# A change to a kernel

A Trainium2 kernel in Tile. Each change is traced through the code before it is run; then its result is given, and at the end why.

## The inputs

From the reference program:

~~~python
D_MODEL = 1024
BATCH = 1
SEQ = 256
DEPTH = 2
HEAD_DIM = 64
A_Q_HEADS = 6
A_KV_HEADS = 2
WINDOW = 128
B_HEADS = 6
MOBA_BLOCK = 256
MOBA_TOPK = 3
MOBA_Q_CHUNK = 64
C_HEADS = 12
FOX_Q_BLOCK = 128
MEM_HEADS = 4
MEM_LEN = 256
EVEN_MIX = (A_Q_HEADS + B_HEADS + MEM_HEADS) * HEAD_DIM
ODD_MIX = (C_HEADS + MEM_HEADS) * HEAD_DIM
EVEN_SPLIT = [A_Q_HEADS * HEAD_DIM, A_KV_HEADS * HEAD_DIM, A_KV_HEADS * HEAD_DIM,
              B_HEADS * HEAD_DIM, B_HEADS * HEAD_DIM, B_HEADS * HEAD_DIM,
              MEM_HEADS * HEAD_DIM, EVEN_MIX]
ODD_SPLIT = [C_HEADS * HEAD_DIM, C_HEADS * HEAD_DIM, C_HEADS * HEAD_DIM, C_HEADS,
             MEM_HEADS * HEAD_DIM, ODD_MIX]
EVEN_IN = sum(EVEN_SPLIT)
ODD_IN = sum(ODD_SPLIT)
N_ALIBI = A_Q_HEADS + B_HEADS
EPS = 1e-6
NEG = -1e30
SCALE = HEAD_DIM ** -0.5
kernel_name = 'hybrid_swa_moba_fox_memory_trunk'
_drawn_inputs = setup_inputs
def setup_inputs(seed: int = 0) -> dict:
    key = jax.random.key(seed)
    ks = jax.random.split(key, 18)
    NE = (DEPTH + 1) // 2
    NO = DEPTH // 2
    D = D_MODEL
    f32 = jnp.float32
    def w(k, shape, fan_in):
        return jax.random.normal(k, shape, f32) * fan_in ** -0.5
    def gain(k, shape):
        return 1.0 + 0.02 * jax.random.normal(k, shape, f32)
    return {
        'x': jax.random.normal(ks[0], (BATCH, SEQ, D), f32),
        'mem': jax.random.normal(ks[1], (BATCH, MEM_LEN, D), f32),
        'e_norm': gain(ks[2], (NE, D)),
        'e_w_in': w(ks[3], (NE, D, EVEN_IN), D),
        'e_qk_norm': gain(ks[4], (NE, 6, HEAD_DIM)),
        'e_sinks': 0.5 * jax.random.normal(ks[5], (NE, A_Q_HEADS), f32),
        'e_mem_norm': gain(ks[6], (NE, D)),
        'e_w_mem_kv': w(ks[7], (NE, D, 2 * MEM_HEADS * HEAD_DIM), D),
        'e_w_out': w(ks[8], (NE, EVEN_MIX, D), EVEN_MIX),
        'o_norm': gain(ks[9], (NO, D)),
        'o_w_in': w(ks[10], (NO, D, ODD_IN), D),
        'o_qk_norm': gain(ks[11], (NO, 4, HEAD_DIM)),
        'o_b_f': jax.random.uniform(ks[12], (NO, C_HEADS), f32, 1.0, 3.0),
        'o_mem_norm': gain(ks[13], (NO, D)),
        'o_w_mem_kv': w(ks[14], (NO, D, 2 * MEM_HEADS * HEAD_DIM), D),
        'o_w_out': w(ks[15], (NO, ODD_MIX, D), ODD_MIX),
    }
def setup_inputs(seed=0):
    import zlib
    import numpy as np
    out = dict(_drawn_inputs(seed))
    spreads = {}
    factors = {'e_norm': 8.0,
     'e_qk_norm': 8.0,
     'e_sinks': 59.08,
     'e_mem_norm': 8.0,
     'o_norm': 7.442,
     'o_qk_norm': 8.0,
     'o_mem_norm': 8.0}
    for name, (base, spread) in spreads.items():
        noise = np.random.default_rng([zlib.crc32(name.encode()), seed]).standard_normal(out[name].shape)
        drawn = base * np.exp(spread * noise) if base else spread * noise
        out[name] = __import__('jax').numpy.asarray(drawn.astype(out[name].dtype))
    for name, factor in factors.items():
        out[name] = (out[name] * factor).astype(out[name].dtype)
    return out
~~~

## The kernel

This version passes the check below.

~~~python
import math
from contextlib import ExitStack
import concourse.bass as bass
import concourse.tile as tile
from concourse import mybir
from concourse.masks import make_identity
from concourse._compat import with_exitstack
F32 = mybir.dt.float32
F32R = mybir.dt.float32r
AF = mybir.ActivationFunctionType
ALU = mybir.AluOpType
AX = mybir.AxisListType
PSUM = bass.MemoryType.PSUM
P = 128
D = 1024
HD = 64
EPS = 1e-6
BIG = 1e30
NKT = D // P
PIECE_KT = 2
NPIECE = NKT // PIECE_KT
W_BUFS = 4
HOIST = 400
PT_BUFS = 3
SQ_BUFS = 2
POST = 0
U_BUFS = {1: 4, 2: 6}
KL_BUFS = {1: 2, 2: 3}
FAST = ("z1", "mem1")
RAW_BUFS = 3
SLOPES = [2.0 ** (-8.0 * h / 12.0) for h in range(1, 13)]
class Chunk:
    def __init__(self, name, act, srcs, post, order=None, perm=False):
        self.name, self.act, self.srcs, self.post = name, act, srcs, post
        self.n = sum(s[2] for s in srcs)
        self.kts = order or [(2 * i, 2 * i + 1) for i in range(NPIECE)]
        self.perm = perm
        self.acc = None
@with_exitstack
def tile_hybrid_trunk(
    ctx: ExitStack,
    tc: tile.TileContext,
    x, mem, e_norm, e_w_in, e_qk_norm, e_sinks, e_mem_norm, e_w_mem_kv, e_w_out,
    o_norm, o_w_in, o_qk_norm, o_b_f, o_mem_norm, o_w_mem_kv, o_w_out, out,
):
    nc = tc.nc
    x, mem, out = x[0], mem[0], out[0]
    e_w_in, e_w_mem_kv, e_w_out = e_w_in[0], e_w_mem_kv[0], e_w_out[0]
    o_w_in, o_w_mem_kv, o_w_out = o_w_in[0], o_w_mem_kv[0], o_w_out[0]
    const = ctx.enter_context(tc.tile_pool(name="const", bufs=1))
    big = ctx.enter_context(tc.tile_pool(name="big", bufs=1))
    wp = ctx.enter_context(tc.tile_pool(name="wp", bufs=W_BUFS))
    qkp = ctx.enter_context(tc.tile_pool(name="qkp", bufs=2))
    wk = ctx.enter_context(tc.tile_pool(name="wk", bufs=2))
    st = ctx.enter_context(tc.tile_pool(name="st", bufs=3))
    ps_acc = ctx.enter_context(tc.tile_pool(name="ps_acc", bufs=2, space=PSUM))
    ps_at = ctx.enter_context(tc.tile_pool(name="ps_at", bufs=4, space=PSUM))
    nc.scalar.preload_act_table_set("natural_log_exp_and_others")
    ident = const.tile([P, P], F32, name="ident")
    make_identity(nc, ident)
    xt = big.tile([P, 2, D], F32, tag="x", name="xt")
    memt = big.tile([P, 2, D], F32, tag="zm", name="memt")
    rows_a = const.tile([P, P], F32, name="rows_a")
    rows_b = const.tile([P, P], F32, name="rows_b")
    nc.vector.memset(rows_a, 0.0)
    nc.scalar.dma_start(rows_a[0:8, :], e_norm[0].rearrange("(k p) -> k p", p=P))
    nc.vector.memset(rows_b, 0.0)
    sink = const.tile([P, 6], F32, name="sink")
    bfc = const.tile([P, 12], F32, name="bfc")
    warm = wk.tile([P, 512], F32, tag="p", name="warm", bufs=4)
    nc.vector.memset(warm, 0.0)
    def small_loads():
        for half in range(2):
            nc.gpsimd.dma_start(rows_b[0:6, half * HD:(half + 1) * HD], e_qk_norm[0])
            nc.gpsimd.dma_start(rows_b[6:10, half * HD:(half + 1) * HD], o_qk_norm[0])
        for j, v in enumerate((e_mem_norm, o_norm, o_mem_norm)):
            nc.gpsimd.dma_start(rows_b[10 + 8 * j:18 + 8 * j, :],
                                v[0].rearrange("(k p) -> k p", p=P))
        nc.gpsimd.dma_start(sink, e_sinks[0:1, :].broadcast_to([P, 6]))
        nc.gpsimd.dma_start(bfc, o_b_f[0:1, :].broadcast_to([P, 12]))
    def newconst(shape, name, value):
        tl = const.tile(shape, F32, name=name)
        nc.gpsimd.memset(tl, value)
        return tl
    ones_c = newconst([P, 1], "ones_c", 1.0)
    cs_aq = const.tile([P, 8], F32, name="cs_aq")
    cs_bq = const.tile([P, 6], F32, name="cs_bq")
    for h in range(6):
        nc.gpsimd.memset(cs_aq[:, h:h + 1], SLOPES[h] ** 2 / HD)
        nc.gpsimd.memset(cs_bq[:, h:h + 1], SLOPES[6 + h] ** 2 / HD)
    nc.gpsimd.memset(cs_aq[:, 6:8], 1.0 / HD)
    cs_one = newconst([P, 8], "cs_one", 1.0 / HD)
    gcol = const.tile([P, 34], F32, name="gcol")
    gn0 = const.tile([P, 8], F32, name="gn0")
    gq = const.tile([P, 10], F32, name="gq")
    mask_b = const.tile([P, 384], F32, name="mask_b")
    mask_a = const.tile([P, 384], F32, name="mask_a")
    mask_c = const.tile([P, 384], F32, name="mask_c")
    tri = const.tile([P, P], F32, name="tri")
    ones = const.tile([P, P], F32, name="ones")
    esel = const.tile([P, 12], F32R, name="esel")
    def causal(tl, fill):
        nc.gpsimd.affine_select(tl[:, 0:128], tl[:, 0:128], pattern=[[-1, 128]],
                                compare_op=ALU.is_ge, fill=fill, base=0, channel_multiplier=1)
        nc.gpsimd.affine_select(tl[:, 128:384], tl[:, 128:384], pattern=[[-1, 256]],
                                compare_op=ALU.is_ge, fill=fill, base=128, channel_multiplier=1)
    def build_consts():
        di = wk.tile([P, 384], mybir.dt.int32, tag="sq", bufs=SQ_BUFS, name="di")
        nc.gpsimd.iota(di[:, 0:128], pattern=[[-1, 128]], base=0, channel_multiplier=1)
        nc.gpsimd.iota(di[:, 128:384], pattern=[[-1, 256]], base=128, channel_multiplier=1)
        nc.gpsimd.tensor_copy(mask_b, di)
        causal(mask_b, BIG)
        nc.gpsimd.tensor_copy(mask_a, mask_b)
        nc.gpsimd.affine_select(mask_a[:, 128:384], mask_a[:, 128:384], pattern=[[1, 256]],
                                compare_op=ALU.is_gt, fill=BIG, base=0, channel_multiplier=-1)
        nc.gpsimd.memset(mask_c, 0.0)
        causal(mask_c, BIG)
        nc.gpsimd.memset(ones, 1.0)
        nc.gpsimd.affine_select(tri, ones, pattern=[[1, P]], compare_op=ALU.is_ge,
                                fill=0.0, base=0, channel_multiplier=-1)
        es = wk.tile([P, 4, 12], F32, tag="sq", bufs=SQ_BUFS, name="es")
        for j in range(4):
            nc.gpsimd.memset(es[:, j, :], 1.0)
            nc.gpsimd.affine_select(es[:, j, :], es[:, j, :], pattern=[[1, 12]],
                                    compare_op=ALU.is_equal, fill=0.0, base=32 * j,
                                    channel_multiplier=-1)
        esf = wk.tile([P, 12], F32, tag="ob", name="esf")
        nc.vector.tensor_reduce(esf, es.rearrange("p j h -> p h j"), axis=AX.X, op=ALU.add)
        nc.vector.tensor_copy(esel, esf)
    def build_gains(rows, dst):
        g_ps = ps_at.tile([P, 512], F32, tag="at", name="g_ps")
        nc.tensor.transpose(g_ps[:, 0:P], rows, ident)
        nc.vector.tensor_copy(dst, g_ps[:, 0:dst.shape[-1]])
    T = {}
    def rsqrt_(v, n, name):
        y = st.tile([P, n], F32, tag="rs_y", name=f"y_{name}")
        t = st.tile([P, n], F32, tag="rs_t", name=f"t_{name}")
        nc.scalar.activation(y, v, AF.Ln)
        nc.scalar.activation(y, y, AF.Exp, scale=-0.5)
        nc.vector.tensor_mul(t, y, y)
        nc.vector.scalar_tensor_tensor(t, t, -0.5, v, op0=ALU.mult, op1=ALU.mult)
        r = st.tile([P, n], F32, tag="rs_r", name=f"r_{name}")
        nc.vector.scalar_tensor_tensor(r, t, 1.5, y, op0=ALU.add, op1=ALU.mult)
        return r
    class Rms:
        def __init__(self, src, name):
            ss = st.tile([P, 2], F32, tag="ss1", name=f"ss_{name}")
            for t in range(2):
                junk = wk.tile([P, D], F32, tag="sq", bufs=SQ_BUFS, name=f"sq_{name}_{t}")
                nc.scalar.activation(junk, src[:, t, :], AF.Square, accum_out=ss[:, t:t + 1])
            self.finish(ss, name)
        def finish(self, ss, name):
            v = st.tile([P, 2], F32, tag="v1", name=f"v_{name}")
            nc.vector.tensor_scalar(v, ss, 1.0 / D, EPS, op0=ALU.mult, op1=ALU.add)
            self.ev = const.tile([P, 2], F32, name=f"ev_{name}")
            nc.vector.tensor_scalar_mul(self.ev, v, HD * EPS)
            y = rsqrt_(v, 2, name)
            self.r = const.tile([P, 2], F32, name=f"r_{name}")
            nc.vector.tensor_copy(self.r, y)
            self.nr = const.tile([P, 2], F32, name=f"nr_{name}")
            nc.vector.tensor_scalar_mul(self.nr, y, -1.0)
    def split_from(hi, lo, src):
        nc.scalar.copy(hi, src)
        nc.vector.tensor_sub(lo, src, hi.bitcast(F32))
    def pair_tiles(tag, name):
        return (big.tile([P, NKT, 256], F32R, tag=tag + "h", name=name + "_hi"),
                big.tile([P, NKT, 256], F32R, tag=tag + "l", name=name + "_lo"))
    def gain_split(hT, items):
        for k, src, g in items:
            hi = nc.scalar.activation(hT[0][:, k, :], src, AF.Copy, scale=g)
        for k, src, g in items:
            nc.vector.scalar_tensor_tensor(hT[1][:, k, :], src, g, hT[0][:, k, :].bitcast(F32),
                                           op0=ALU.mult, op1=ALU.subtract)
        return hi
    def turn(src, k0, name):
        tp = ps_at.tile([P, 2, 256], F32, tag="at", name=f"tp_{name}_{k0}")
        for t in range(2):
            for j in range(2):
                nc.tensor.transpose(tp[:, j, t * P:(t + 1) * P],
                                    src[:, t, (k0 + j) * P:(k0 + j + 1) * P], ident)
        return tp
    def turn_x0(hT, t, k0):
        tp = ps_at.tile([P, 4, P], F32, tag="at", name=f"tp_x0_{t}_{k0}")
        for j in range(4):
            nc.tensor.transpose(tp[:, j, :], xt[:, t, (k0 + j) * P:(k0 + j + 1) * P], ident)
        tt = slice(t * P, (t + 1) * P)
        return gain_split([y[:, :, tt] for y in hT],
                          [(k0 + j, tp[:, j, :], gn0[:, k0 + j:k0 + j + 1]) for j in range(4)])
    def turn_x1(hT, k0):
        tp = turn(xt, k0, "x1")
        return gain_split(hT, [(k0 + j, tp[:, j, :], gcol[:, 18 + k0 + j:19 + k0 + j])
                               for j in range(2)])
    pieces = []
    def add_chunk(c):
        for i in range(NPIECE):
            pieces.append((c, i))
    state = {"dma": 0, "prep": 0}
    raws, preps = {}, {}
    def emit_dma(i):
        c, p = pieces[i]
        k0, k1 = c.kts[p]
        raw = wp.tile([P, PIECE_KT, 512], F32, tag="raw", name=f"raw_{c.name}_{p}", bufs=RAW_BUFS)
        raws[i] = raw
        at = 0
        for w, c0, n in c.srcs:
            cols, to = slice(c0, c0 + n), slice(at, at + n)
            at += n
            if c.perm and k0 == 0:
                for hf in range(2):
                    nc.sync.dma_start(
                        raw[hf * HD:(hf + 1) * HD, :, to],
                        w[hf * 192:hf * 192 + 128, cols].rearrange("(k p) c -> p k c", p=HD))
            elif c.perm and k0 == 2:
                for hf in range(2):
                    nc.sync.dma_start(raw[hf * HD:(hf + 1) * HD, 0, to],
                                      w[hf * 192 + 128:hf * 192 + 192, cols])
                nc.sync.dma_start(raw[:, 1, to], w[3 * P:4 * P, cols])
            else:
                nc.sync.dma_start(raw[:, :, to],
                                  w[k0 * P:(k1 + 1) * P, cols].rearrange("(k p) c -> p k c", p=P))
    def emit_prep(i):
        c, p = pieces[i]
        raw = raws.pop(i)
        hi = wp.tile([P, PIECE_KT, 512], F32R, tag="whi", name=f"whi_{c.name}_{p}")
        lo = wp.tile([P, PIECE_KT, 512], F32R, tag="wlo", name=f"wlo_{c.name}_{p}")
        nc.scalar.copy(hi[:, :, :c.n], raw[:, :, :c.n])
        nc.vector.tensor_sub(lo[:, :, :c.n], raw[:, :, :c.n], hi[:, :, :c.n].bitcast(F32))
        preps[i] = (hi, lo)
    def advance(i):
        n = len(pieces)
        while state["dma"] < min(n, i + W_BUFS + RAW_BUFS - 1) and \
                state["dma"] < state["prep"] + RAW_BUFS:
            emit_dma(state["dma"])
            state["dma"] += 1
        while state["prep"] < min(n, i + W_BUFS):
            emit_prep(state["prep"])
            state["prep"] += 1
            if state["dma"] < n and state["dma"] < state["prep"] + RAW_BUFS:
                emit_dma(state["dma"])
                state["dma"] += 1
    def emit_mm(i):
        c, p = pieces[i]
        hi, lo = preps.pop(i)
        aT = c.act()
        if p == 0:
            c.acc = ps_acc.tile([P, 2, 512], F32, tag="acc", name=f"acc_{c.name}")
        ks = range(c.kts[p][0], c.kts[p][1] + 1)
        steps = [(j, k, t) for j, k in enumerate(ks) for t in range(2)]
        if p in (0, NPIECE - 1):
            steps.sort(key=lambda x: x[2])
        for j, k, t in steps:
            a_hi = aT[0][:, k, t * P:(t + 1) * P]
            a_lo = aT[1][:, k, t * P:(t + 1) * P]
            o = c.acc[:, t, :c.n]
            first = p == 0 and j == 0
            last = p == NPIECE - 1 and j == PIECE_KT - 1
            nc.tensor.matmul(o, a_hi, hi[:, j, :c.n], start=first, stop=False)
            nc.tensor.matmul(o, a_hi, lo[:, j, :c.n], start=False, stop=False)
            nc.tensor.matmul(o, a_lo, hi[:, j, :c.n], start=False, stop=last)
        if p == NPIECE - 1:
            with tc.high_priority(offset=POST):
                c.post(c.acc)
    def qk_post(acc, c0, n, cs, rms, name, blocks, perm_a=False, mid=None):
        w = n * HD
        sq = wk.tile([P, 2, 512], F32, tag="sq", bufs=SQ_BUFS, name=f"qsq_{name}")
        nc.scalar.activation(sq[:, :, :w], acc[:, :, c0:c0 + w], AF.Square)
        if mid:
            mid()
        ss = st.tile([P, 2, n], F32, tag="ss", name=f"qss_{name}")
        nc.vector.tensor_reduce(ss, sq[:, :, :w].rearrange("p t (h d) -> p t h d", d=HD),
                                axis=AX.X, op=ALU.add)
        v = st.tile([P, 2 * n], F32, tag="vv", name=f"qv_{name}")
        for t in range(2):
            nc.vector.scalar_tensor_tensor(v[:, t * n:(t + 1) * n], ss[:, t, :],
                                           rms.ev[:, t:t + 1], cs[:, :n],
                                           op0=ALU.add, op1=ALU.mult)
        r = rsqrt_(v, 2 * n, name)
        qn = wk.tile([P, 2, 512], F32, tag="sq", bufs=SQ_BUFS, name=f"qn_{name}")
        r3 = r.rearrange("p (t h) -> p t h", t=2)
        for t in range(2):
            rb = r3[:, t, :, None].broadcast_to([P, n, HD])
            src = acc[:, t, c0:c0 + w].rearrange("p (h d) -> p h d", d=HD)
            if perm_a:
                dst = qn[:, t, 0:384].rearrange("p (i f d) -> p f i d", f=2, d=HD)
                for f in range(2):
                    nc.vector.tensor_mul(dst[:, f], src[:, 3 * f:3 * f + 3, :],
                                         rb[:, 3 * f:3 * f + 3, :])
                nc.vector.tensor_mul(qn[:, t, 384:512].rearrange("p (h d) -> p h d", d=HD),
                                     src[:, 6:8, :], rb[:, 6:8, :])
            else:
                nc.vector.tensor_mul(qn[:, t, :w].rearrange("p (h d) -> p h d", d=HD), src, rb)
        b0 = 0
        for kind, key, nb, gain in blocks:
            for g in range(0, nb, 2):
                m = min(2, nb - g)
                tp = ps_at.tile([P, 2, 256], F32, tag="at", name=f"qt_{name}_{b0}_{g}")
                for j in range(m):
                    for t in range(2):
                        b = b0 + g + j
                        nc.tensor.transpose(tp[:, j, t * P:(t + 1) * P],
                                            qn[:, t, b * P:(b + 1) * P], ident)
                (q_parts if kind == "q" else k_parts)(key, g, tp, m, gain)
            b0 += nb
    HALF = (slice(0, HD), slice(HD, P))
    def q_parts(key, b, tp, m, gain):
        u = qkp.tile([P, 2, m, 256], F32R, tag=f"u{m}", name=f"u_{key}{b}", bufs=U_BUFS[m])
        for f in range(2):
            own = HALF[f]
            nc.scalar.activation(u[own, f], tp[own, :m, :], AF.Copy, scale=gain[own])
        for f in range(2):
            own, other = HALF[f], HALF[1 - f]
            nc.vector.scalar_tensor_tensor(u[other, f], tp[own, :m, :], gain[own],
                                           u[own, f].bitcast(F32),
                                           op0=ALU.mult, op1=ALU.subtract)
        for j in range(m):
            T[key, b + j] = (u, j)
    def k_parts(key, b, tp, m, gain):
        u = qkp.tile([P, 2, m, 256], F32R, tag=f"u{m}", name=f"u_{key}{b}", bufs=U_BUFS[m])
        lo = qkp.tile([P, m, 256], F32R, tag=f"kl{m}", name=f"kl_{key}{b}", bufs=KL_BUFS[m])
        for f in range(2):
            for half in HALF:
                nc.scalar.activation(u[half, f], tp[HALF[f], :m, :], AF.Copy, scale=gain[HALF[f]])
        for f in range(2):
            own = HALF[f]
            nc.vector.scalar_tensor_tensor(lo[own], tp[own, :m, :], gain[own],
                                           u[own, f].bitcast(F32),
                                           op0=ALU.mult, op1=ALU.subtract)
        for j in range(m):
            T[key, b + j] = (u, lo, j)
    def v_post(acc, c0, n, rms, dst):
        for t in range(2):
            nc.vector.tensor_scalar_mul(dst[:, t, :], acc[:, t, c0:c0 + n], rms.r[:, t:t + 1])
    def silu_post(acc, rms, zs):
        s = wk.tile([P, 2, 512], F32, tag="sq", bufs=SQ_BUFS, name="sg")
        for t in range(2):
            nc.scalar.activation(s[:, t, :], acc[:, t, :], AF.Exp, scale=rms.nr[:, t:t + 1])
        nc.scalar.activation(s, s, AF.Ln, bias=ones_c)
        nc.scalar.activation(s, s, AF.Exp, scale=-1.0)
        for t in range(2):
            nc.vector.scalar_tensor_tensor(zs[:, t, :], acc[:, t, :], rms.r[:, t:t + 1],
                                           s[:, t, :], op0=ALU.mult, op1=ALU.mult)
    units = []
    pend = []
    def pump(n=1):
        while n > 0 and units:
            ready, fn = units[0]
            if not ready():
                return
            units.pop(0)
            fn()
            n -= 1
    def add_pair(pr):
        units.append((pr.s_ready, pr.scores))
        if pend:
            pv = pend.pop()
            units.append((pv.s_ready, pv.transp))
            units.append((pv.v_ready, pv.values))
        pend.append(pr)
    def end_pairs():
        while pend:
            pv = pend.pop()
            units.append((pv.s_ready, pv.transp))
            units.append((pv.v_ready, pv.values))
    class Pair:
        def __init__(self, name, kind, q, k, v, heads, layer, kt_out, v_ready, zsel, vcols):
            self.name, self.kind = name, kind
            self.q, self.k, self.v = q, k, v
            self.heads, self.layer, self.kt_out = heads, layer, kt_out
            self.zsel, self.vcols = zsel, vcols
            self.s_ready = lambda: True
            self.v_ready = v_ready
        def scores(self):
            nm = st.tile([P, 2, 2], F32, tag="nm", name=f"nm_{self.name}")
            sums = st.tile([P, 2, 2], F32, tag="sums", name=f"sum_{self.name}")
            self.sums = sums
            self.p = []
            (uq, jq), (uk, lk, jk) = T[self.q], T[self.k]
            full = self.kind == "m"
            edges = [(0, 256), (256, 512)] if full else [(0, 128), (128, 384)]
            for f in range(2):
                h = self.heads[f]
                rr = HALF[f]
                s = ps_at.tile([P, 512], F32, tag="at", name=f"s_{self.name}_{f}")
                for t in range(2):
                    o, tt = s[:, 256 * t:256 * t + 256], slice(t * P, (t + 1) * P)
                    nc.tensor.matmul(o, uq[:, f, jq, tt], uk[:, f, jk, :], start=True, stop=False)
                    nc.tensor.matmul(o, uq[rr, f, jq, tt], lk[rr, jk, :], start=False,
                                     stop=self.kind != "c")
                    if self.kind == "c":
                        nc.tensor.matmul(o, esel[rr, h:h + 1].broadcast_to([HD, P]),
                                         T["ct"][rr, :], start=False, stop=True)
                pt = wk.tile([P, 512], F32, tag="p", name=f"p_{self.name}_{f}", bufs=4)
                self.p.append(pt)
                if full:
                    nc.vector.tensor_reduce(nm[:, f, :], s.rearrange("p (t k) -> p t k", t=2),
                                            axis=AX.X, op=ALU.min)
                    src = s
                else:
                    mask = {"a": mask_a, "b": mask_b, "c": mask_c}[self.kind]
                    scale = {"a": SLOPES[h], "b": SLOPES[6 + h] if h < 6 else 0.0,
                             "c": 1.0}[self.kind]
                    init = negsink[:, h:h + 1] if self.kind == "a" else 3.0e38
                    for t, (a, b) in enumerate(edges):
                        nc.vector.tensor_tensor_reduce(
                            out=pt[:, a:b], in0=s[:, 256 * t:256 * t + b - a], in1=mask[:, a:b],
                            scale=scale, scalar=init, op0=ALU.add, op1=ALU.min,
                            accum_out=nm[:, f, t:t + 1])
                    src = pt
                for t, (a, b) in enumerate(edges):
                    nc.scalar.activation(pt[:, a:b], src[:, a:b], AF.Exp, scale=-1.0,
                                         bias=nm[:, f, t:t + 1], accum_out=sums[:, f, t:t + 1])
            if self.kind == "a":
                es = st.tile([P, 2, 2], F32, tag="es", name=f"es_{self.name}")
                for f in range(2):
                    h = self.heads[f]
                    nc.vector.tensor_scalar_add(es[:, f, :], nm[:, f, :], sink[:, h:h + 1])
                nc.scalar.activation(es, es, AF.Exp)
                nc.vector.tensor_add(sums, sums, es)
        def transp(self):
            self.pT = []
            full = self.kind == "m"
            order = [0, 2, 1, 3] if full else [0, 1, 2]
            w = P * len(order)
            for f in range(2):
                tp = ps_at.tile([P, 512], F32, tag="at", name=f"tp_{self.name}_{f}")
                for j, b in enumerate(order):
                    nc.tensor.transpose(tp[:, j * P:(j + 1) * P],
                                        self.p[f][:, b * P:(b + 1) * P], ident)
                pT = wk.tile([P, 512], F32, tag="pT", name=f"pT_{self.name}_{f}", bufs=PT_BUFS)
                nc.scalar.copy(pT[:, :w], tp[:, :w])
                self.pT.append(pT)
        def values(self):
            full = self.kind == "m"
            rec = st.tile([P, 2, 2], F32, tag="rec", name=f"rec_{self.name}")
            nc.vector.reciprocal(rec, self.sums)
            o = ps_at.tile([P, 2, 256], F32, tag="at", name=f"o_{self.name}")
            v = self.v()
            for kt in range(2):
                q0 = 0 if (full or kt == 0) else P
                for f in range(2):
                    c = self.vcols[f]
                    nc.tensor.matmul(o[f * HD:(f + 1) * HD, 0, q0:256], v[:, kt, c:c + HD],
                                     self.pT[f][:, 256 * kt:256 * kt + 256 - q0],
                                     start=kt == 0, stop=kt == 1)
            zs = wk.tile([P, 2, P], F32, tag="zs", name=f"zs_{self.name}")
            zsil = zsils[self.layer]
            for t in range(2):
                nc.gpsimd.tensor_mul(
                    zs[:, t, :].rearrange("p (f d) -> p f d", d=HD), self.zsel(zsil, t),
                    rec[:, :, t:t + 1].broadcast_to([P, 2, HD]))
            for t in range(2):
                nc.tensor.transpose(o[:, 1, t * P:(t + 1) * P], zs[:, t, :], ident)
            ob = wk.tile([P, 256], F32, tag="ob", name=f"ob_{self.name}")
            nc.scalar.copy(ob, o[:, 0, :])
            nc.vector.tensor_mul(ob, ob, o[:, 1, :])
            yT = yTs[self.layer]
            split_from(yT[0][:, self.kt_out, :], yT[1][:, self.kt_out, :], ob)
            done.add(f"o{self.layer}_{self.kt_out}")
    negsink = const.tile([P, 6], F32, name="negsink")
    zsils, yTs, R, hTs, hms = {}, {}, {}, {}, {}
    done = set()
    def pairs_cols(c):
        return lambda z, t: z[:, t, c:c + P].rearrange("p (f d) -> p f d", d=HD)
    def post_ch0(acc):
        qk_post(acc, 0, 8, cs_aq, R[0], "ch0",
                [("q", "aq", 3, gq[:, 0:1]), ("k", "ak", 1, gcol[:, 1:2])], perm_a=True)
        for i in range(3):
            add_pair(Pair(f"a{i}", "a", ("aq", i), ("ak", 0), lambda: T["av"], (i, i + 3), 0, i,
                          lambda: "z0" in done and "ch1" in done,
                          lambda z, t, i=i: z[:, t, 0:384].rearrange(
                              "p (f j d) -> p f j d", f=2, d=HD)[:, :, i, :],
                          (0, HD)))
    def post_ch1(acc):
        T["av"] = qkp.tile([P, 2, 128], F32, tag="av", name="av", bufs=1)
        qk_post(acc, 128, 6, cs_bq, R[0], "ch1", [("q", "bq", 3, gq[:, 2:3])],
                mid=lambda: v_post(acc, 0, 128, R[0], T["av"]))
        done.add("ch1")
    def post_ch2(acc):
        T["bv"] = qkp.tile([P, 2, 384], F32, tag="v4", name="bv", bufs=1)
        qk_post(acc, 0, 6, cs_one, R[0], "ch2", [("k", "bk", 3, gcol[:, 3:4])],
                mid=lambda: v_post(acc, 384, 128, R[0], T["bv"][:, :, 0:128]))
        for i in range(3):
            add_pair(Pair(f"b{i}", "b", ("bq", i), ("bk", i), lambda: T["bv"],
                          (2 * i, 2 * i + 1), 0, 3 + i,
                          lambda i=i: "ch3" in done and ("z0" if i < 1 else "z1") in done,
                          pairs_cols(384 + P * i), (P * i, P * i + HD)))
    def post_ch3(acc):
        qk_post(acc, 256, 4, cs_one, R[0], "ch3", [("q", "mq0", 2, gq[:, 4:5])],
                mid=lambda: v_post(acc, 0, 256, R[0], T["bv"][:, :, 128:384]))
        done.add("ch3")
        add_mem_pairs(0, lambda: "z1" in done)
        end_pairs()
    def add_mem_pairs(layer, ready):
        for i in range(2):
            add_pair(Pair(f"m{layer}{i}", "m", (f"mq{layer}", i), (f"mk{layer}", i),
                          lambda: T[f"mv{layer}"], (2 * i, 2 * i + 1), layer, 6 + i, ready,
                          pairs_cols(768 + P * i), (P * i, P * i + HD)))
    def post_memkv(layer, grow):
        def f(acc):
            T[f"mv{layer}"] = qkp.tile([P, 2, 256], F32, tag="mv", name=f"mv{layer}", bufs=3)
            qk_post(acc, 0, 4, cs_one, R["m"], f"mem{layer}",
                    [("k", f"mk{layer}", 2, gcol[:, grow:grow + 1])],
                    mid=lambda: v_post(acc, 256, 256, R["m"], T[f"mv{layer}"]))
        return f
    def post_z(layer, half):
        def f(acc):
            if layer not in zsils:
                zsils[layer] = big.tile([P, 2, D], F32, tag="zm", name=f"z{layer}")
                yTs[layer] = pair_tiles("TC", f"yT{layer}")
            silu_post(acc, R[layer], zsils[layer][:, :, 512 * half:512 * half + 512])
            done.add(f"z{half}" if layer == 0 else f"y{half}")
        return f
    def post_out(layer, half):
        def f(acc):
            dst = xt[:, :, 512 * half:512 * half + 512]
            if layer == 1:
                for t in range(2):
                    o = wk.tile([P, 512], F32, tag="p", name=f"o_{half}_{t}", bufs=4)
                    nc.vector.tensor_add(o, acc[:, t, :], dst[:, t, :])
                    nc.sync.dma_start(out[t * P:(t + 1) * P, 512 * half:512 * half + 512], o)
                return
            if half == 0:
                hTs[1] = pair_tiles("TA", "hT1")
                T["ss1"] = const.tile([P, 2, 2], F32, name="ss_x1")
            with tc.high_priority(offset=HOIST):
                for j in range(2):
                    cc = slice(256 * j, 256 * j + 256)
                    nc.vector.tensor_add(dst[:, :, cc], acc[:, :, cc], dst[:, :, cc])
                    hi = turn_x1(hTs[1], 4 * half + 2 * j)
                with tc.issue_after(hi.ins):
                    for t in range(2):
                        junk = wk.tile([P, 512], F32, tag="p", name=f"sq_x1_{half}_{t}", bufs=4)
                        nc.scalar.activation(junk, dst[:, t, :], AF.Square,
                                             accum_out=T["ss1"][:, half, t:t + 1])
                if half == 1:
                    ss = st.tile([P, 2], F32, tag="ss1", name="ss_x1s")
                    nc.vector.tensor_add(ss, T["ss1"][:, 0, :], T["ss1"][:, 1, :])
                    R[1] = Rms.__new__(Rms)
                    R[1].finish(ss, "x1")
        return f
    def post_cfmq(acc):
        xf = st.tile([P, 2, 12], F32, tag="f1", name="xf")
        for t in range(2):
            nc.vector.scalar_tensor_tensor(xf[:, t, :], acc[:, t, 0:12], R[1].r[:, t:t + 1], bfc,
                                           op0=ALU.mult, op1=ALU.add)
        qk_post(acc, 12, 4, cs_one, R[1], "cfmq", [("q", "mq1", 2, gq[:, 8:9])])
        add_mem_pairs(1, lambda: "y1" in done)
        a = st.tile([P, 2, 12], F32, tag="f2", name="fa")
        nc.vector.scalar_tensor_tensor(a, xf, -1.0, xf, op0=ALU.mult, op1=ALU.max)
        e = st.tile([P, 2, 12], F32, tag="f3", name="fe")
        nc.scalar.activation(e, a, AF.Exp, scale=-1.0)
        u = st.tile([P, 2, 12], F32, tag="f4", name="fu")
        nc.vector.tensor_scalar_add(u, e, 1.0)
        ln = st.tile([P, 2, 12], F32, tag="f5", name="fl")
        nc.scalar.activation(ln, u, AF.Ln)
        ru = st.tile([P, 2, 12], F32, tag="f6", name="fr")
        nc.vector.reciprocal(ru, u)
        nc.vector.scalar_tensor_tensor(u, u, -1.0, e, op0=ALU.add, op1=ALU.subtract)
        nc.vector.tensor_mul(u, u, ru)
        nc.vector.tensor_sub(u, u, ln)
        lf = wk.tile([P, 2, P], F32, tag="ob", name="lf")
        nc.vector.memset(lf, 0.0)
        nc.vector.scalar_tensor_tensor(lf[:, :, 0:12], xf, 0.0, u, op0=ALU.min, op1=ALU.add)
        for j in range(1, 4):
            nc.vector.tensor_copy(lf[:, :, 32 * j:32 * j + 12], lf[:, :, 0:12])
        cp = ps_at.tile([P, 512], F32, tag="at", name="cT_ps")
        nc.tensor.matmul(cp[:, 0:128], lf[:, 0, :], tri, start=True, stop=True)
        nc.tensor.matmul(cp[:, 128:256], lf[:, 0, :], ones, start=True, stop=False)
        nc.tensor.matmul(cp[:, 128:256], lf[:, 1, :], tri, start=False, stop=True)
        ct = const.tile([P, 256], F32R, name="ct")
        chi = const.tile([P, 256], F32R, name="chi")
        nc.scalar.copy(chi, cp[:, 0:256])
        for j in range(4):
            jj = slice(32 * j, 32 * j + 32)
            if j % 2 == 0:
                nc.scalar.copy(ct[jj, :], cp[jj, 0:256])
            else:
                nc.vector.tensor_sub(ct[jj, :], cp[jj, 0:256], chi[jj, :].bitcast(F32))
        T["ct"] = ct
    def add_fox(j, q, k, v, blk):
        add_pair(Pair(f"c{j}", "c", (q, blk), (k, blk), v, (2 * j, 2 * j + 1), 1, j,
                      lambda: ("va" if j >= 4 else "vb") in done and f"y{j // 4}" in done,
                      pairs_cols(P * j), (P * blk, P * blk + HD)))
    def post_qka(acc):
        qk_post(acc, 0, 8, cs_one, R[1], "qka",
                [("q", "qa", 2, gq[:, 6:7]), ("k", "ka", 2, gcol[:, 7:8])])
        for j in (4, 5):
            add_fox(j, "qa", "ka", lambda: T["va"], j - 4)
    def post_va(acc):
        T["va"] = qkp.tile([P, 2, 256], F32, tag="mv", name="va", bufs=3)
        v_post(acc, 0, 256, R[1], T["va"])
        done.add("va")
    def post_qb(acc):
        qk_post(acc, 0, 8, cs_one, R[1], "qb", [("q", "qb", 4, gq[:, 6:7])])
    def post_kb(acc):
        qk_post(acc, 0, 8, cs_one, R[1], "kb", [("k", "kb", 4, gcol[:, 7:8])])
        for j in range(4):
            add_fox(j, "qb", "kb", lambda: T["vb"], j)
        end_pairs()
    def post_vb(acc):
        T["vb"] = qkp.tile([P, 2, 512], F32, tag="v4", name="vb", bufs=1)
        v_post(acc, 0, 512, R[1], T["vb"])
        done.add("vb")
    def h(layer):
        return lambda: hTs[layer]
    def hm(layer):
        return lambda: hms[layer]
    for name, src, post in (
            ("ch0", (e_w_in, 0, 512), post_ch0),
            ("mem0", (e_w_mem_kv, 0, 512), post_memkv(0, 5)), ("ch1", (e_w_in, 512, 512), post_ch1),
            ("z0", (e_w_in, 2048, 512), post_z(0, 0)), ("ch2", (e_w_in, 1024, 512), post_ch2),
            ("ch3", (e_w_in, 1536, 512), post_ch3),
            ("z1", (e_w_in, 2560, 512), post_z(0, 1)),
            ("mem1", (o_w_mem_kv, 0, 512), post_memkv(1, 9))):
        act = hm(int(name[3])) if name.startswith("mem") else h(0)
        add_chunk(Chunk(name, act, [src], post))
    for c in range(2):
        add_chunk(Chunk(f"out0{c}", lambda: yTs[0], [(e_w_out, 512 * c, 512)], post_out(0, c),
                        perm=True))
    for name, srcs, post in (
            ("cfmq", [(o_w_in, 2304, 268)], post_cfmq),
            ("y1", [(o_w_in, 2572 + 512, 512)], post_z(1, 1)),
            ("va", [(o_w_in, 2048, 256)], post_va),
            ("qka", [(o_w_in, 512, 256), (o_w_in, 1280, 256)], post_qka),
            ("qb", [(o_w_in, 0, 512)], post_qb),
            ("kb", [(o_w_in, 768, 512)], post_kb),
            ("vb", [(o_w_in, 1536, 512)], post_vb),
            ("y0", [(o_w_in, 2572, 512)], post_z(1, 0))):
        add_chunk(Chunk(name, h(1), srcs, post))
    fin = [Chunk(f"out1{c}", lambda: yTs[1], [(o_w_out, 512 * c, 512)], post_out(1, c),
                 order=[(6, 7), (4, 5), (0, 1), (2, 3)]) for c in range(2)]
    for i in range(NPIECE):
        for c in range(2):
            pieces.append((fin[c], i))
    nc.sync.dma_start(xt[:, 0, :], x[0:P, :])
    emit_dma(0)
    nc.sync.dma_start(xt[:, 1, :], x[P:2 * P, :])
    for i in range(1, RAW_BUFS):
        emit_dma(i)
    state["dma"] = RAW_BUFS
    wps = ps_at.tile([P, 512], F32, tag="at", name="wps")
    for i in range(2):
        nc.tensor.matmul(wps, warm[:, 0:P], warm, start=True, stop=True)
    build_gains(rows_a, gn0)
    hTs[0] = pair_tiles("TA", "hT0")
    for t in range(2):
        for k0 in (0, 4):
            hi0 = turn_x0(hTs[0], t, k0)
    memT = big.tile([P, NKT, 256], F32, tag="memT", name="memT")
    def build_memT():
        for k0 in range(0, NKT, 2):
            tp = turn(memt, k0, "m")
            nc.scalar.copy(memT[:, k0:k0 + 2, :], tp)
        R["m"] = Rms(memt, "m")
    def build_hm(layer):
        hms[layer] = pair_tiles("TB", f"hmT{layer}")
        gain_split(hms[layer], [(k, memT[:, k, :], gcol[:, 10 + 16 * layer + k:11 + 16 * layer + k])
                                for k in range(NKT)])
    for i in range(len(pieces)):
        c, p = pieces[i]
        advance(i)
        if i == 0:
            with tc.issue_after(hi0.ins):
                R[0] = Rms(xt, "x0")
            small_loads()
            build_gains(rows_b, gcol)
            nc.vector.tensor_scalar_mul(gq, gcol[:, 0:10], -(HD ** -0.5))
            nc.vector.tensor_scalar_mul(negsink, sink, -1.0)
            build_consts()
        if i == 0:
            for t in range(2):
                nc.sync.dma_start(memt[:, t, :], mem[t * P:(t + 1) * P, :])
            build_memT()
            build_hm(0)
        if c.name == "z1" and p == 2:
            build_hm(1)
        if c.name.startswith("out"):
            need = [f"o{c.name[3]}_{k}" for k in c.kts[p]]
            while not all(n in done for n in need):
                before = len(units)
                pump(1)
                assert len(units) < before
        emit_mm(i)
        pump(2 if c.name in FAST else 1)
_INS = ['x', 'mem', 'e_norm', 'e_w_in', 'e_qk_norm', 'e_sinks', 'e_mem_norm', 'e_w_mem_kv',
        'e_w_out', 'o_norm', 'o_w_in', 'o_qk_norm', 'o_b_f', 'o_mem_norm', 'o_w_mem_kv',
        'o_w_out']
_OUTS = [((1, 256, 1024), 'float32')]
def kernel(**inputs):
    import numpy as _np
    import concourse.bacc as _bacc
    import concourse.tile as _tile
    from concourse import mybir as _mybir
    from concourse.bass_utils import run_bass_kernel_spmd as _run
    nc = _bacc.Bacc("TRN2", target_bir_lowering=False, num_devices=1)
    arrays, args = {}, []
    for name in _INS:
        a = _np.ascontiguousarray(inputs[name])
        arrays[f"in_{name}_dram"] = a
        args.append(nc.dram_tensor(f"in_{name}_dram", a.shape, _mybir.dt.from_np(a.dtype),
                                   kind="ExternalInput").ap())
    for i, (shape, dtype) in enumerate(_OUTS):
        dt = _mybir.dt.from_np(_np.dtype(dtype))
        args.append(nc.dram_tensor(f"out_{i}_dram", shape, dt, kind="ExternalOutput").ap())
    with _tile.TileContext(nc, schedule_with_timeline_sim=True) as tc:
        tile_hybrid_trunk(tc, *args)
    r = _run(nc, [arrays], core_ids=[0])
    return r.results[0]["out_0_dram"]
~~~

## The check

Each version is built for the chip and then run in the instruction-level simulator with its race detector on. The run must end, and the outputs must be finite and agree with the reference within bounds. A version can fail by a data race, a semaphore race, a deadlock, NaN or inf, wrong values, a read of memory that it has not written, or a refusal by the build. The simulator fills memory that was never written with NaN and refuses most reads of bytes that still belong to an earlier tile. Tile gives a tile its slot at its first write; tiles of one tag take their slots in the order in which the code first writes them, while other ready work may be reordered; a deadlock over slots is found when the kernel is built. The race detector takes semaphore waits and drains, with what follows from them, as order. Queue order serves between TensorE's matmuls and transposes, except in the row-tile case below; on another engine it does not order a compute instruction's write after an earlier compute instruction's read, whatever the distance. It also counts as data races, when nothing orders them, two engines on one PSUM bank and 32-partition quadrant, reads included; two matmuls from different row tiles of one tiling mode into one bank and quadrant; and two Pool instructions in which different Q7 cores both read or both write the same 16 partitions, the cores being counted from each operand's start partition. A wait on an engine's compute instruction covers its earlier compute instructions. Most reads of SBUF or PSUM bytes last written under another tensor's name are refused, padding included.

## Change 1, to the kernel above

~~~diff
--- before.py
+++ after.py
@@ -26,7 +26,7 @@
 POST = 0
 U_BUFS = {1: 4, 2: 6}
 KL_BUFS = {1: 2, 2: 3}
-FAST = ("z1", "mem1")
+BACKLOG = 3
 RAW_BUFS = 3
 SLOPES = [2.0 ** (-8.0 * h / 12.0) for h in range(1, 13)]
 class Chunk:
@@ -59,7 +59,7 @@
     ident = const.tile([P, P], F32, name="ident")
     make_identity(nc, ident)
     xt = big.tile([P, 2, D], F32, tag="x", name="xt")
-    memt = big.tile([P, 2, D], F32, tag="zm", name="memt")
+    memt = big.tile([P, 2, D], F32, tag="TBh", name="memt")
     rows_a = const.tile([P, P], F32, name="rows_a")
     rows_b = const.tile([P, P], F32, name="rows_b")
     nc.vector.memset(rows_a, 0.0)
@@ -331,14 +331,13 @@
         for t in range(2):
             nc.vector.tensor_scalar_mul(dst[:, t, :], acc[:, t, c0:c0 + n], rms.r[:, t:t + 1])
     def silu_post(acc, rms, zs):
+        for t in range(2):
+            nc.vector.tensor_scalar_mul(zs[:, t, :], acc[:, t, :], rms.r[:, t:t + 1])
         s = wk.tile([P, 2, 512], F32, tag="sq", bufs=SQ_BUFS, name="sg")
-        for t in range(2):
-            nc.scalar.activation(s[:, t, :], acc[:, t, :], AF.Exp, scale=rms.nr[:, t:t + 1])
+        nc.scalar.activation(s, zs, AF.Exp, scale=-1.0)
         nc.scalar.activation(s, s, AF.Ln, bias=ones_c)
         nc.scalar.activation(s, s, AF.Exp, scale=-1.0)
-        for t in range(2):
-            nc.vector.scalar_tensor_tensor(zs[:, t, :], acc[:, t, :], rms.r[:, t:t + 1],
-                                           s[:, t, :], op0=ALU.mult, op1=ALU.mult)
+        nc.vector.tensor_mul(zs, zs, s)
     units = []
     pend = []
     def pump(n=1):
@@ -606,10 +605,10 @@
     def hm(layer):
         return lambda: hms[layer]
     for name, src, post in (
-            ("ch0", (e_w_in, 0, 512), post_ch0),
-            ("mem0", (e_w_mem_kv, 0, 512), post_memkv(0, 5)), ("ch1", (e_w_in, 512, 512), post_ch1),
-            ("z0", (e_w_in, 2048, 512), post_z(0, 0)), ("ch2", (e_w_in, 1024, 512), post_ch2),
-            ("ch3", (e_w_in, 1536, 512), post_ch3),
+            ("z0", (e_w_in, 2048, 512), post_z(0, 0)), ("ch0", (e_w_in, 0, 512), post_ch0),
+            ("ch1", (e_w_in, 512, 512), post_ch1),
+            ("mem0", (e_w_mem_kv, 0, 512), post_memkv(0, 5)),
+            ("ch2", (e_w_in, 1024, 512), post_ch2), ("ch3", (e_w_in, 1536, 512), post_ch3),
             ("z1", (e_w_in, 2560, 512), post_z(0, 1)),
             ("mem1", (o_w_mem_kv, 0, 512), post_memkv(1, 9))):
         act = hm(int(name[3])) if name.startswith("mem") else h(0)
@@ -667,10 +666,12 @@
             nc.vector.tensor_scalar_mul(gq, gcol[:, 0:10], -(HD ** -0.5))
             nc.vector.tensor_scalar_mul(negsink, sink, -1.0)
             build_consts()
-        if i == 0:
+        if i == 1:
             for t in range(2):
                 nc.sync.dma_start(memt[:, t, :], mem[t * P:(t + 1) * P, :])
+        if i == 4:
             build_memT()
+        if i == 8:
             build_hm(0)
         if c.name == "z1" and p == 2:
             build_hm(1)
@@ -681,7 +682,7 @@
                 pump(1)
                 assert len(units) < before
         emit_mm(i)
-        pump(2 if c.name in FAST else 1)
+        pump(2 if len(units) > BACKLOG else 1)
 _INS = ['x', 'mem', 'e_norm', 'e_w_in', 'e_qk_norm', 'e_sinks', 'e_mem_norm', 'e_w_mem_kv',
         'e_w_out', 'o_norm', 'o_w_in', 'o_qk_norm', 'o_b_f', 'o_mem_norm', 'o_w_mem_kv',
         'o_w_out']
~~~

### Trace

1. Hunks in order.
 - Constants: `FAST` becomes `BACKLOG = 3`.
 - `memt`: tag `zm` becomes `TBh` in pool `big` (bufs=1).
 - `silu_post`: z goes into `zs` first, the sigmoid is taken from `zs`, then an in-place multiply. It touches `acc`, `zs`, one `sq` slot; `rms.nr` loses its reader.
 - Chunk list: z0, ch0, ch1, mem0, ch2, ch3, z1, mem1.
 - Main loop: memt DMA at i=1, `build_memT` at i=4, `build_hm(0)` at i=8.
 - Pump: two units when `len(units) > BACKLOG`, else one.

2. `FAST`: its only use was the pump line, which the last hunk replaces. No dangling name remains.

3. `memt` in `TBh`. Size: 2*1024*4 = 8192 B per partition; `hmT0_hi` is 8*256*4 = 8192 B, so the slot does not grow. Order of writers: memt (DMA, i=1), `hmT0_hi` (i=8), `hmT1_hi` (z1, p 2). Readers of memt are the transposes in `turn(memt, k0, "m")` and the Squares in `Rms(memt, "m")`, both written at i=4, before `build_hm(0)` writes. Can hmT0 overwrite memt too early? Its first write needs the slot, and the release depends on all accessors, Squares included. Could a memt reader need hmT0? The transposes need ident and PSUM; the Squares need `sq`. No cycle. `build_hm` reads `memT`, a separate tag. `gain_split` fills k = 0..7, all 256 columns, so no matmul meets bytes under memt's name.

4. `zm` now holds z0's tile and then z1-layer's. The first write of `zsils[0]` is at i=3 and no longer waits on memt. Columns 0:512 come from chunk z0, 512:1024 from z1. Readers: a pairs use columns 0:384 after "z0"; b0 uses 384:512 after "z0"; b1 and b2 use 512:768 and m pairs 768:1024 after "z1". No half is read unwritten. `zsils[1]` is first written at y1's post; out00 and out01 have already forced every o0_k, so every layer 0 reader stands earlier.

5. `silu_post`, shapes. `zs` is `zsils[layer][:, :, 512*half : +512]`, [P,2,512]; `s` is [P,2,512]. The two `tensor_scalar_mul` write [P,512] each with a [P,1] pointer. `activation(s, zs, AF.Exp, scale=-1.0)` reads SBUF, legal on ScalarE. `tensor_mul(zs, zs, s)` has two SBUF inputs starting at partition 0 and exact in-place output. Order DVE write, ACT read, DVE write, then Pool reads in `values`: Tile tracks all of these on the zs tile. Could the in-place multiply land before the Exp has read zs? It needs s after the third activation, so no.

6. Values: before, exp(acc * -r), now exp(-(acc*r)); the product is rounded once either way. Result z * exp(-ln(1+e^-z)) is the same function. With gain about 8, z has deviation near 8 and extremes near 45, so e^45 is about 3e19, finite in fp32. Same function family (Exp, Ln) as the preloaded set. `nr` is still written and never read, which leaves only a dead write.

7. Does any early chunk read something built later? z0 is pieces 0-3: act `h(0)` is `hTs[0]`, built before the loop; `R[0]` is made at i=0 and read in the post at i=3; `ones_c` is set at the top. ch0 is 4-7: gcol, gq, cs_aq are ready from i=0. ch1 is 8-11. mem0 is 12-15: `hms[0]` exists from i=8 and `R["m"]` from i=4, read at i=15. ch2 is 16-19, ch3 20-23, z1 24-27, mem1 28-31; `build_hm(1)` runs at i=26, after mem0's last matmul at i=15.

8. DMA queue: is there a cycle through SP? At i=1 `advance(1)` has issued raws up to piece 7. raw 7 needs prep 4, whose whi slot (4 bufs) needs matmul 0. None depends on memt, and memt's own DMA has an empty slot. The transposes at i=4 follow it.

9. `sq` (2 slots), code order: two x0 Squares, di, es, sg (i=3), two memt Squares (i=4), qsq_ch0, qn_ch0 (i=7), and so on. Each is freed by readers written before the next claim but one: es by the `esf` reduce, sg by the final multiply. qsq and qn coexist in two slots as ch0 needs. `mid` in ch1 and mem0 takes no sq.

10. qkp slots. u1: aq2, ak0, bq2, bk2 fill 4 of 4. u2: aq0, bq0, mk0, bk0, mq0, mk1 fill 6 of 6; mem0 moving behind ch1 only swaps order. mq1 is the seventh, at cfmq, after all layer 0 scores. kl2: mk0, bk0, mk1 are 3 of 3. kl1: ak, bk are 2 of 2. mv: mv0, mv1, va are 3 of 3.

11. Layer 1, u2: mk1, mq1, qa, ka, qb0, qb2 are six, so kb0 and kb2 need two of them released, such as mk1 and mq1. Does the new pump issue those scores in time? The cfmq post leaves s m10, s m11, t m10, v m10: four units, more than 3, so two are pumped at once and both scores are out. kb's post is many pieces later. Closed.

12. Pump FIFO. Units run s(i+1), t(i), v(i), so live `p` tiles are at most 4 of 4, `sums` 2 of 3, pT 2 of 3. The pump's rate does not alter that order. First trips: the ch0 post adds s a0; s a1, t a0, v a0; s a2, t a1, v a1: seven units, two pumped (s a0, s a1). At i=8 t a0 goes and v a0 then blocks until "ch1"; `pump` returns, no loop. After i=11 it is ready. b1 onwards block on z1, which ends at i=27.

13. Forced loop: `assert len(units) < before`. At out00 z0, z1, ch1, ch3 are all in `done`, so each head is ready; `end_pairs` ran in ch3, so the m01 values are queued. For out10, y1, y0, va, vb are in and kb called `end_pairs`. The assert holds. The junk `p` tiles in `post_out(0, 0)` come at its p=3, after o0_6 and o0_7, so no score tile of layer 0 still claims p.

14. PSUM: acc of z0 is [P,2,512], two banks, now read by DVE only, with Tile's tracking after the last matmul. `ps_at` gains no tile; the four memt turns only move from i=0 to i=4, each evacuated by an ACT copy.

15. Weighing: the riskiest new access is hmT0's write over memt's bytes; it closes on `R["m"] = Rms(memt, "m")` standing at i=4, ahead of `build_hm(0)` at i=8, with the slot released only after those reads. The in-place `zs` closes on its dependency through s. No fault was found in the printed lines; the version is expected to pass.

Verdict before the run: it passes the check (chance of passing: 92 in 100).

### Result

The version passed the check.

## Why change 1 passed

A near version deadlocked:

~~~text
DeadlockException: Deadlock detected!
Tile z0_357 (needed by I-360, InstTensorScalarPtr from kernel.py::335) is waiting for a slot of tag 'zm' of pool 'big' (bufs=1); all of that tag's slots are held by memt_86.
Tile hmT1_hi_1313 (needed by I-1315, InstActivation from kernel.py::170) is waiting for a slot of tag 'TBh' of pool 'big' (bufs=1); all of that tag's slots are held by hmT0_hi_596.
Tile acc_ch1_614 (needed by I-615, InstMatmult from kernel.py::257) is waiting for a slot of tag 'acc' of pool 'ps_acc' (bufs=2); all of that tag's slots are held by acc_ch0_418, acc_z0_288.
[cut]
~~~

From that version to this one:

~~~diff
--- before.py
+++ after.py
@@ -60,5 +60,5 @@
     make_identity(nc, ident)
     xt = big.tile([P, 2, D], F32, tag="x", name="xt")
-    memt = big.tile([P, 2, D], F32, tag="zm", name="memt")
+    memt = big.tile([P, 2, D], F32, tag="TBh", name="memt")
     rows_a = const.tile([P, P], F32, name="rows_a")
     rows_b = const.tile([P, P], F32, name="rows_b")
~~~

The change moves z0 to the front, so the DVE write of `zsils[0]` stands at i=3, before `build_memT` at i=4 reads `memt`. This could most easily have broken over a slot. With `tag="TBh"`, z0 owns `zm` from its first write. `hmT0_hi` takes over the bytes of `memt` at i=8, after the transposes and `R["m"] = Rms(memt, "m")`.

The near version differs only in keeping `memt` in `zm`. Its message says z0_357 waits for that one slot, held by memt_86. `memt` is released only after its Squares. Their `sq` tiles are first written after `sg`, and `sg` is written by an Exp that reads the z0 tile. That closes the cycle: z0 waits for memt, the Squares wait behind `sg`, and `sg` waits for z0.

The `sq` link is likely, because the cut message does not name it. It fits hmT0_hi_596 already holding `TBh`: its first write reads `memT` at k = 0, so the transposes had at least begun and are unlikely to be what blocked. The waits of acc_ch1 and hmT1_hi follow from the stall.

The deciding rule is that tiles of one tag are first written in code order and a slot frees after its accessors. Its first half comes from the check's statement; the second half, the release after all accessors, is what step 3 of the trace uses. In the original kernel z0 came after mem0, with the `memt` reads at i=0.

On a chip. No chip run of this version is shown, and a pass in the simulator leaves that open.

The trace in hindsight. Steps 3 and 4 decided it: `memt` leaves `zm`, so z0's first write "no longer waits on memt", and the Squares stand before `hmT0_hi`. Step 9 lists the `sq` order (two x0 Squares, di, es, sg, two memt Squares) but does not say that `sg` ahead of the memt Squares would close a cycle if `memt` held `zm`.

Recounts agree: raws up to piece 7 at i=1, six `u2` tiles, seven units after ch0, four after cfmq. Step 6's deviation and extremes are estimates. The pass settles the doubts about finiteness, the pump and the `TBh` handover in the simulator.

To carry over. When a chunk is moved ahead of the code that reads an older tile, check whether its first write needs that tile's slot, and whether the older tile's remaining readers need scratch slots of a tag that the moved chunk claims first.
